# A change to a kernel

A Trainium2 kernel in Tile for eight cores. Each change is traced through the code before it is run; then its result is given, and at the end why.

## The reference

~~~python
import math
import jax, jax.numpy as jnp
from jax import lax
import numpy as np
D_MODEL = 2048
BATCH = 1
SEQ = 256
DEPTH = 1
CHUNK = 64
Q_BLOCK = 128
CONV_WIDTH = D_MODEL // 2
ATTN_WIDTH = D_MODEL - CONV_WIDTH
CONV_KERNEL = 31
N_HEADS = 8
V_HEAD_DIM = ATTN_WIDTH // N_HEADS
QK_HEAD_DIM = V_HEAD_DIM // 2
D_FF = 5632
N_MOD = 9
IN_WIDTH = 2 * CONV_WIDTH + 3 * ATTN_WIDTH
EPS = 1e-6
NEG_INF = -1e30
kernel_name = 'hybrid_conformer_diffattn_macaron_block'
def rms_norm(x, g):
    xf = x.astype(jnp.float32)
    y = xf * lax.rsqrt(jnp.mean(xf * xf, axis=-1, keepdims=True) + EPS)
    return (y * g.astype(jnp.float32)).astype(x.dtype)
def layer_norm(x, g, b):
    xf = x.astype(jnp.float32)
    mu = jnp.mean(xf, axis=-1, keepdims=True)
    xc = xf - mu
    y = xc * lax.rsqrt(jnp.mean(xc * xc, axis=-1, keepdims=True) + EPS)
    return (y * g.astype(jnp.float32) + b.astype(jnp.float32)).astype(x.dtype)
def modulate(h, shift, scale):
    return h * (1 + scale) + shift
def swiglu(h, w_gate, w_up, w_down):
    return (jax.nn.silu(h @ w_gate) * (h @ w_up)) @ w_down
def alibi_slopes():
    return 2.0 ** (-8.0 * (jnp.arange(N_HEADS, dtype=jnp.float32) + 1.0) / N_HEADS)
def lambda_init_fn(layer_idx):
    return 0.8 - 0.6 * math.exp(-0.3 * layer_idx)
def conformer_conv(u, b_in, w_dw, b_dw, ln_g, ln_b):
    u = u + b_in
    a, g = jnp.split(u, 2, axis=-1)
    v = a * jax.nn.sigmoid(g)
    v = lax.conv_general_dilated(
        v, w_dw[:, None, :], window_strides=(1,),
        padding=[(CONV_KERNEL - 1, 0)],
        dimension_numbers=('NWC', 'WIO', 'NWC'),
        feature_group_count=CONV_WIDTH) + b_dw
    return jax.nn.silu(layer_norm(v, ln_g, ln_b))
def diff_attention(q, k, v, lam, subln_g, lam_init):
    B, S = q.shape[0], q.shape[1]
    n_blk = S // Q_BLOCK
    scale = QK_HEAD_DIM ** -0.5
    slopes = alibi_slopes()
    k_pos = jnp.arange(S)
    k_chunk = k_pos // CHUNK
    q_blocks = q.reshape(B, n_blk, Q_BLOCK, N_HEADS, 2, QK_HEAD_DIM).transpose(1, 0, 2, 3, 4, 5)
    def block(args):
        q_blk, i = args
        q_pos = i * Q_BLOCK + jnp.arange(Q_BLOCK)
        s = jnp.einsum('bqhmd,bkhmd->bhmqk', q_blk, k).astype(jnp.float32) * scale
        dist = jnp.abs(q_pos[:, None] - k_pos[None, :]).astype(jnp.float32)
        allowed = k_chunk[None, :] <= (q_pos // CHUNK)[:, None]
        s = jnp.where(allowed, s - slopes[None, :, None, None, None] * dist, NEG_INF)
        p = jax.nn.softmax(s, axis=-1)
        a = p[:, :, 0] - lam * p[:, :, 1]
        return jnp.einsum('bhqk,bkhe->bqhe', a.astype(v.dtype), v)
    o = lax.map(block, (q_blocks, jnp.arange(n_blk)))
    o = o.transpose(1, 0, 2, 3, 4).reshape(B, S, N_HEADS, V_HEAD_DIM)
    o = rms_norm(o, subln_g) * (1.0 - lam_init)
    return o.reshape(B, S, ATTN_WIDTH)
def setup_float32(seed: int = 0) -> dict:
    key = jax.random.key(0)
    ks = jax.random.split(key, 26)
    f32 = jnp.float32
    D, L = D_MODEL, DEPTH
    def nrm(k, shape, std):
        return jax.random.normal(k, shape, f32) * std
    return {
        'x': nrm(ks[0], (BATCH, SEQ, D), 1.0),
        'c': nrm(ks[1], (BATCH, D), 1.0),
        'w_ada': nrm(ks[2], (L, D, N_MOD * D), 0.5 * D ** -0.5),
        'b_ada': nrm(ks[3], (L, N_MOD * D), 0.01),
        'g_pre': 1.0 + nrm(ks[4], (L, 3, D), 0.02),
        'g_post': 1.0 + nrm(ks[5], (L, 3, D), 0.02),
        'w_ffn1_gate': nrm(ks[6], (L, D, D_FF), D ** -0.5),
        'w_ffn1_up': nrm(ks[7], (L, D, D_FF), D ** -0.5),
        'w_ffn1_down': nrm(ks[8], (L, D_FF, D), D_FF ** -0.5),
        'w_in': nrm(ks[9], (L, D, IN_WIDTH), D ** -0.5),
        'b_in_conv': nrm(ks[10], (L, 2 * CONV_WIDTH), 0.02),
        'w_dw': nrm(ks[11], (L, CONV_KERNEL, CONV_WIDTH), CONV_KERNEL ** -0.5),
        'b_dw': nrm(ks[12], (L, CONV_WIDTH), 0.02),
        'conv_ln_g': 1.0 + nrm(ks[13], (L, CONV_WIDTH), 0.02),
        'conv_ln_b': nrm(ks[14], (L, CONV_WIDTH), 0.02),
        'lam_q1': nrm(ks[15], (L, QK_HEAD_DIM), 0.1),
        'lam_k1': nrm(ks[16], (L, QK_HEAD_DIM), 0.1),
        'lam_q2': nrm(ks[17], (L, QK_HEAD_DIM), 0.1),
        'lam_k2': nrm(ks[18], (L, QK_HEAD_DIM), 0.1),
        'subln_g': 1.0 + nrm(ks[19], (L, V_HEAD_DIM), 0.02),
        'w_out': nrm(ks[20], (L, CONV_WIDTH + ATTN_WIDTH, D), (CONV_WIDTH + ATTN_WIDTH) ** -0.5),
        'w_ffn2_gate': nrm(ks[21], (L, D, D_FF), D ** -0.5),
        'w_ffn2_up': nrm(ks[22], (L, D, D_FF), D ** -0.5),
        'w_ffn2_down': nrm(ks[23], (L, D_FF, D), D_FF ** -0.5),
    }
def reference_float32(x, c, w_ada, b_ada, g_pre, g_post, w_ffn1_gate, w_ffn1_up, w_ffn1_down,
              w_in, b_in_conv, w_dw, b_dw, conv_ln_g, conv_ln_b,
              lam_q1, lam_k1, lam_q2, lam_k2, subln_g, w_out,
              w_ffn2_gate, w_ffn2_up, w_ffn2_down):
    B, S = x.shape[0], x.shape[1]
    split_pts = [2 * CONV_WIDTH, 2 * CONV_WIDTH + ATTN_WIDTH, 2 * CONV_WIDTH + 2 * ATTN_WIDTH]
    for l in range(DEPTH):
        lam_init = lambda_init_fn(l)
        mod = (jax.nn.silu(c) @ w_ada[l] + b_ada[l])[:, None, :]
        sh1, sc1, gt1, sh2, sc2, gt2, sh3, sc3, gt3 = jnp.split(mod, N_MOD, axis=-1)
        h = modulate(rms_norm(x, g_pre[l, 0]), sh1, sc1)
        x = x + 0.5 * gt1 * rms_norm(swiglu(h, w_ffn1_gate[l], w_ffn1_up[l], w_ffn1_down[l]), g_post[l, 0])
        h = modulate(rms_norm(x, g_pre[l, 1]), sh2, sc2)
        proj = h @ w_in[l]
        u_conv, q, k, v = jnp.split(proj, split_pts, axis=-1)
        y_conv = conformer_conv(u_conv, b_in_conv[l], w_dw[l], b_dw[l], conv_ln_g[l], conv_ln_b[l])
        q = q.reshape(B, S, N_HEADS, 2, QK_HEAD_DIM)
        k = k.reshape(B, S, N_HEADS, 2, QK_HEAD_DIM)
        v = v.reshape(B, S, N_HEADS, V_HEAD_DIM)
        lam = (jnp.exp(jnp.sum(lam_q1[l].astype(jnp.float32) * lam_k1[l].astype(jnp.float32)))
               - jnp.exp(jnp.sum(lam_q2[l].astype(jnp.float32) * lam_k2[l].astype(jnp.float32)))
               + lam_init)
        y_attn = diff_attention(q, k, v, lam, subln_g[l], lam_init)
        y_mix = jnp.concatenate([y_conv, y_attn], axis=-1) @ w_out[l]
        x = x + gt2 * rms_norm(y_mix, g_post[l, 1])
        h = modulate(rms_norm(x, g_pre[l, 2]), sh3, sc3)
        x = x + 0.5 * gt3 * rms_norm(swiglu(h, w_ffn2_gate[l], w_ffn2_up[l], w_ffn2_down[l]), g_post[l, 2])
    return x
_drawn_inputs = setup_float32
def setup_float32(seed=0):
    import zlib
    import numpy as np
    out = dict(_drawn_inputs(seed))
    spreads = {}
    factors = {'b_ada': 3.969,
     'g_pre': 6.218,
     'g_post': 7.78,
     'b_in_conv': 22.445,
     'b_dw': 8.0,
     'conv_ln_g': 36.788,
     'conv_ln_b': 37.711,
     'lam_q1': 4.996,
     'lam_k1': 6.773,
     'lam_q2': 5.318,
     'lam_k2': 8.0,
     'subln_g': 34.344}
    for name, (base, spread) in spreads.items():
        noise = np.random.default_rng([zlib.crc32(name.encode()), seed]).standard_normal(out[name].shape)
        drawn = base * np.exp(spread * noise) if base else spread * noise
        out[name] = __import__('jax').numpy.asarray(drawn.astype(out[name].dtype))
    for name, factor in factors.items():
        out[name] = (out[name] * factor).astype(out[name].dtype)
    return out
def setup_inputs():
    return {k: jnp.asarray(v).astype(jnp.bfloat16) for k, v in setup_float32(0).items()}
def reference(**inputs):
    out = reference_float32(**{k: v.astype(jnp.float32) for k, v in inputs.items()})
    return jax.tree.map(lambda v: v.astype(jnp.bfloat16), out)
~~~

## The kernel

This version passes the check below. Parts that the changes do not touch are left out, as marked.

~~~python
import numpy as np
import concourse.bass as bass
import concourse.tile as tile
from concourse import mybir
from concourse.masks import make_identity
BF = mybir.dt.bfloat16
F16 = mybir.dt.float16
F32 = mybir.dt.float32
I32 = mybir.dt.int32
AF = mybir.ActivationFunctionType
ALU = mybir.AluOpType
AX = mybir.AxisListType
GROUPS = [list(range(8))]
ALL8 = ("core_a", "core_b", "hbm")
D = 2048
KT = 16
SEQ = 256
FF = 704
EPS = 1e-6
NEG = -1e30
NH = 2
TG = SEQ // NH
TO = TG // 8
LAM_INIT = 0.8 - 0.6
LOOKAHEAD = 5
LAG = 4
def input_shard_spec():
    return {
# ... lines 29 to 39 left out
        "conv_ln_b": (None, ALL8),
    }
def kernel(tc: tile.TileContext, ins: dict, outs: list) -> None:
    import contextlib
    nc = tc.nc
    pid = nc.partition_id()
    ET = mybir.EngineType
    with contextlib.ExitStack() as es:
        es.enter_context(nc.allow_low_precision("bf16 operands"))
        es.enter_context(nc.allow_non_contiguous_dma(reason="small vectors"))
        es.enter_context(tc.manual_schedule(engines={ET.PE, ET.Activation, ET.DVE, ET.Pool, ET.SP}))
        _body(tc, nc, es, pid, ins, outs[0])
def _body(tc, nc, es, pid, ins, out):
    cp = es.enter_context(tc.sbuf_pool(name="const", bufs=1))
# ... lines 54 to 56 left out
    wk = es.enter_context(tc.sbuf_pool(name="work", bufs=1))
    wk2 = es.enter_context(tc.sbuf_pool(name="work2", bufs=2))
# ... lines 59 to 62 left out
    def stps():
        return pst.tile([128, 512], F32, name="st")
    def trps(dt=BF):
        return pst.tile([128, 1024], dt, name="tr", tag="st")
    loads = []
    def load(dst, src):
        i = nc.sync.dma_start(out=dst, in_=src)
        if len(loads) >= LOOKAHEAD:
            tc.add_manual_dep(i.ins, loads[-LOOKAHEAD].ins.name,
                              mybir.DependencyInfo(mybir.DependencyClass.Sync, mybir.DependencyReason.DATA),
                              reason="bounded DMA queue")
        loads.append(i)
    ada_w = {}
    def load_ada(i):
        t = wap.tile([128, 2, D], BF, name="ada")
        for j in range(2):
            for q in range(2):
                load(t[:, j, q * 1024:(q + 1) * 1024],
                     ins["w_ada"][0, j * 128:(j + 1) * 128, i * D + q * 1024:i * D + (q + 1) * 1024])
        ada_w[i] = t
    def load_gu(l):
        res = []
        for kt in range(KT):
# ... lines 86 to 93 stand in the diff
        for q in range(2):
            for i in range(6):
                n = 128 if i < 5 else 64
                load(res[i][0:n, q * 1024:(q + 1) * 1024], ins[f"w_ffn{l}_down"][0, i * 128:i * 128 + n, q * 1024:(q + 1) * 1024])
        return res
    stc = cp.tile([2, 128], BF, name="stc")
    nc.sync.dma_start(out=stc[:], in_=ins["c"][0].rearrange("(j p) -> j p", p=128))
    load_ada(1)
    load_ada(0)
    xs = []
    xt = cp.tile([128, 2, D], BF, name="xt", tag="xt")
    for i in range(2):
        t = xt[:, i, :]
        for q in range(2):
            load(t[:, q * 1024:(q + 1) * 1024], ins["x"][0, i * 128:(i + 1) * 128, q * 1024:(q + 1) * 1024])
        xs.append(t)
    stA = cp.tile([96, 128], BF, name="stA")
    nc.scalar.dma_start(out=stA[0:48, :], in_=ins["g_pre"][0].rearrange("l (k p) -> (l k) p", p=128))
    nc.scalar.dma_start(out=stA[48:96, :], in_=ins["g_post"][0].rearrange("l (k p) -> (l k) p", p=128))
    stB = cp.tile([128, 128], BF, name="stB")
# ... lines 114 to 120 stand in the diff
    nc.vector.memset(ones_d[:], 1.0 / D)
    ones_v = cp.tile([128, 128], BF, name="ones_v")
    nc.vector.memset(ones_v[:], 1.0 / 128.0)
    ones_f = cp.tile([128, 128], F32, name="ones_f")
    nc.vector.memset(ones_f[:], 1.0)
    ones_c = cp.tile([128, 1], F32, name="ones_c")
    nc.vector.memset(ones_c[:], 1.0 / 1024.0)
    nc.vector.memset(wd_tail[64:128, :], 0.0)
    at = []
    for g in range(NH):
        t = cp.tile([128, 6, TG], BF, name=f"at{g}")
        nc.vector.memset(t[64:128, 5, :], 0.0)
        at.append(t)
    ps = trps()
# ... lines 135 to 142 stand in the diff
    gpp = cp.tile([128, 96], F32, name="gpp")
    bada = cp.tile([128, 144], F32, name="bada")
    ps = trps()
    nc.tensor.transpose(ps[:, 0:96], stA[:, :], ident[0:96, 0:96])
    nc.vector.tensor_copy(gpp[:], ps[:, 0:96])
    ps = trps()
# ... lines 149 to 169 stand in the diff
        nstream[0] += 1
        return tc.collective(replica_groups=GROUPS, shared_outs=outs, sems=sems, stream=f"s{nstream[0] % 14}")
    def ada_send(ids):
        n = len(ids)
        part = cp.tile([128, n * 16], F32, name=f"adap{ids[0]}")
        rec = cp.tile([128, 8, n * 16], F32, name=f"adar{ids[0]}")
        with coll([rec[:]], 1) as cc:
            ps = stps()
            for a, i in enumerate(ids):
                w = ada_w[i]
                for m in range(16):
                    for j in range(2):
                        nc.tensor.matmul(ps[:, (a * 16 + m) * 2:(a * 16 + m) * 2 + 2], lhsT=w[:, j, m * 128:(m + 1) * 128],
                                         rhs=cT[:, j, :], start=j == 0, stop=j == 1)
            nc.vector.tensor_reduce(part[:], ps[:, 0:n * 32].rearrange("p (f u) -> p f u", u=2), AX.X, ALU.add)
            inc = cc.remote_dma_broadcast_einops(rec[:], part[:], remote_sem=cc.sems[0], repeat="R p f -> S p R f")
            cc.wait_inc(cc.sems[0], inc, acquire=[rec[:]])
        return ids, rec
    def ada_recv(pending):
        ids, rec = pending
        n = len(ids)
        res = cp.tile([128, n * 16], F32, name=f"adas{ids[0]}")
        nc.vector.tensor_reduce(res[:], rec[:].rearrange("p r f -> p f r"), AX.X, ALU.add)
        for a, i in enumerate(ids):
            m = cp.tile([128, 16], F32, name=f"mod{i}")
            nc.vector.tensor_add(m[:], res[:, a * 16:(a + 1) * 16], bada[:, i * 16:(i + 1) * 16])
            mod[i] = m
    def scale_vec(i, l):
        t = cp.tile([128, 16], F32, name=f"A{l}")
        nc.vector.scalar_tensor_tensor(t[:], mod[i][:], 1.0, gpp[:, l * 16:(l + 1) * 16], ALU.add, ALU.mult)
        return t
    def gate_vec(i, l, f):
        t = cp.tile([128, 16], F32, name=f"G{l}")
        nc.vector.scalar_tensor_tensor(t[:], mod[i][:], f, gpp[:, 48 + l * 16:48 + (l + 1) * 16], ALU.mult, ALU.mult)
        return t
    h1 = cp.tile([128, KT, SEQ], F16, name="h1", tag="h1")
    def x_stats(i):
# ... lines 207 to 214 stand in the diff
    def x_mod(i, dg, q):
        ps = mmps()
        for k in range(4):
            kt = q * 4 + k
            nc.tensor.matmul(ps[:, k * 128:(k + 1) * 128], lhsT=xs[i][:, kt * 128:(kt + 1) * 128], rhs=dg[:], start=True, stop=True)
        yield
        for k in range(4):
            kt = q * 4 + k
            dst = h1[:, kt, i * 128:(i + 1) * 128]
            if k % 2:
                nc.scalar.activation(dst, ps[:, k * 128:(k + 1) * 128], AF.Identity, bias=S1[:, kt:kt + 1], scale=A1[:, kt:kt + 1])
            else:
                nc.vector.tensor_scalar(dst, ps[:, k * 128:(k + 1) * 128], A1[:, kt:kt + 1], S1[:, kt:kt + 1], ALU.mult, ALU.add)
        yield
    pend = ada_send([1, 0])
    dg0 = x_stats(0)
# ... lines 231 to 242 stand in the diff
    load_ada(4)
    load_ada(3)
    def gu_tiles():
        return [mmps() for _ in range(3)]
    def gu_step(wg, pts, h, g, kt):
        for i in range(5):
            for a in range(2):
                c = (i % 2) * 256 + a * 128
                nc.tensor.matmul(pts[i // 2][:, c:c + 128], lhsT=wg[kt][:, a, i * 128:(i + 1) * 128], rhs=h(kt, g),
                                 start=kt == 0 and c == 0, stop=kt == KT - 1, skip_group_check=True)
    def gu_tail(wg, pts, h, g):
        for kt in range(KT):
            for a in range(2):
# ... lines 256 to 272 stand in the diff
                nc.tensor.matmul(ps, lhsT=wd[i][:, m * 128:(m + 1) * 128], rhs=at[g][:, i, :], start=i == 0, stop=i == 5)
        return contract
    def scatter(recs, contract, scale, g):
        rec = wk.tile([128, 2, 8, 8 * TO], BF, name=f"rr{g}")
        recs[g] = rec
        for c in range(2):
            snd = wk2.tile([128, 8, 8, TO], BF, name=f"snd{g}")
            with coll([rec[:, c]], 1) as cc:
                for b in range(2):
                    ps = mmps()
                    for mm in range(4):
                        contract(ps[:, mm * 128:(mm + 1) * 128], c * 8 + b * 4 + mm)
                    src = ps[:].rearrange("p (m s t) -> p s m t", m=4, s=8)
                    if b:
# ... lines 287 to 294 stand in the diff
            yield
    def bt(v):
        return v[:].unsqueeze(2).to_broadcast([128, KT, TO])
    def bk(v):
        return v[:].unsqueeze(1).to_broadcast([128, KT, TO])
    def mean_sq(src_sq):
        ps = stps()
        for kt in range(KT):
            nc.tensor.matmul(ps[:, 0:TO], lhsT=ones_d[:], rhs=src_sq[:, kt, :], start=kt == 0, stop=kt == KT - 1)
        return rstd_of(ps[:, 0:TO], TO, "t")
    xres = []
    def residual(rec, g, G):
        yps = stps()
        for c in range(2):
            for r in range(8):
                nc.tensor.matmul(yps[:, c * 8 * TO:(c + 1) * 8 * TO], lhsT=ident[:], rhs=rec[:, c, r, :], start=r == 0, stop=r == 7)
        y3 = yps[:, 0:KT * TO].rearrange("p (k t) -> p k t", t=TO)
        sq = wk2.tile([128, KT, TO], BF, name="sq")
        nc.scalar.activation(sq[:], y3, AF.Square)
        t1 = wk2.tile([128, KT, TO], F32, name="t1")
        nc.vector.tensor_mul(t1[:], y3, bt(G))
        yield
        r = mean_sq(sq)
        nc.vector.tensor_mul(t1[:], t1[:], bk(r))
        nc.vector.tensor_add(xres[g][:], xres[g][:], t1[:])
        yield
    def next_h(hout, g, A, S):
        xr = xres[g]
        sq = wk2.tile([128, KT, TO], BF, name="sq")
        nc.scalar.activation(sq[:], xr[:], AF.Square)
        t1 = wk2.tile([128, KT, TO], F32, name="t1")
        nc.vector.tensor_mul(t1[:], xr[:], bt(A))
        yield
        r = mean_sq(sq)
        nc.vector.tensor_mul(t1[:], t1[:], bk(r))
        hs = wk2.tile([128, KT, TO], F16, name="hs")
        nc.vector.tensor_add(hs[:], t1[:], bt(S))
        hr = wk.tile([128, 2, 8, 8 * TO], F16, name=f"hr{g}")
        with coll([hr[:]], 2) as cc:
            for c in range(2):
                inc = cc.remote_dma_broadcast_einops(
                    hr[:, c], hs[:, c * 8:(c + 1) * 8, :].rearrange("p k t -> p (k t)"),
                    remote_sem=cc.sems[c], repeat="R p f -> S p R f")
                cc.wait_inc(cc.sems[c], inc, acquire=[hr[:, c]])
        v = hr[:].rearrange("p c r (k t) -> p c k r t", t=TO)
        hout[g] = lambda kt: v[:, kt // 8, kt % 8]
        yield
    def chain(*gens):
        for x in gens:
            yield from x
    def step(gen, n=1):
        for _ in range(n):
            next(gen, None)
# ... lines 348 to 353 stand in the diff
        gu_step(wg1, ptA, hh, 0, kt)
    for q in range(4):
        drain(x_mod(1, dg1, q))
# ... lines 357 to 413 stand in the diff
    pend = ada_send([4, 3])
    w_in = cp.tile([128, KT, 640], BF, name="w_in")
    for b in (1, 0, 2, 3, 4):
        for q in range(4):
            load(w_in[:, q * 4:(q + 1) * 4, b * 128:(b + 1) * 128],
                 ins["w_in"][0, q * 512:(q + 1) * 512, bass.ds(pid * 128 + b * 1024, 128)].rearrange("(k p) c -> p k c", p=128))
    w_o = cp.tile([128, 2, D], BF, name="w_o")
    for q in range(2):
        for b in range(2):
            load(w_o[:, b, q * 1024:(q + 1) * 1024], ins["w_out"][0, bass.ds(pid * 128 + b * 1024, 128), q * 1024:(q + 1) * 1024])
# ... lines 424 to 430 stand in the diff
    step(RA)
    ada_recv(pend)
# ... lines 433 to 463 stand in the diff
    qT = cp.tile([128, SEQ], F16, name="qT")
    kT = cp.tile([128, SEQ], F16, name="kT")
    vT = cp.tile([128, SEQ], BF, name="vT")
    v_tok = cp.tile([128, 2, 128], BF, name="v_tok")
    def proj(ps, b, g):
        for kt in range(KT):
            nc.tensor.matmul(ps, lhsT=w_in[:, kt, b * 128:(b + 1) * 128], rhs=h2[g](kt), start=kt == 0, stop=kt == KT - 1)
    def conv_path(lnr, g):
# ... lines 472 to 483 stand in the diff
            nc.tensor.matmul(pc[:, 0:TG], lhsT=diag[:, k, :], rhs=vpad[:, k + g * TG:k + (g + 1) * TG], start=k == 0, stop=k == 30)
        cv = wk.tile([128, 2, TG], F32, name=f"cv{g}")
        nc.scalar.activation(cv[:, 1, :], pc[:, 0:TG], AF.Square, bias=v_bdw)
        nc.vector.tensor_scalar(cv[:, 0, :], pc[:, 0:TG], v_bdw, None, ALU.add)
        yield
        ps = stps()
        nc.tensor.matmul(ps[0:1, 0:256], lhsT=ones_c[:, 0:1], rhs=cv[:].rearrange("p a t -> p (a t)"), start=True, stop=True)
        lst = wk.tile([1, 256], F32, name=f"lst{g}")
        nc.scalar.copy(lst[:], ps[0:1, 0:256])
        lsr = wk.tile([8, 256], F32, name=f"lsr{g}")
        with coll([lsr[:]], 1) as cc:
            inc = cc.remote_dma_broadcast_einops(lsr[:], lst[:], remote_sem=cc.sems[0], repeat="R p f -> S (R p) f")
            cc.wait_inc(cc.sems[0], inc, acquire=[lsr[:]])
        yield
        ps = stps()
        nc.tensor.matmul(ps[:, 0:256], lhsT=ones_f[0:8, :], rhs=lsr[:], start=True, stop=True)
        mean = wk.tile([128, TG], F32, name="mean")
        nc.scalar.copy(mean[:], ps[:, 0:TG])
        msq = wk.tile([128, TG], F32, name="msq")
        nc.scalar.activation(msq[:], ps[:, 0:TG], AF.Square)
# ... lines 504 to 518 stand in the diff
        tok = slice(g * TG, (g + 1) * TG)
        nk = TG * (g + 1)
        ps = mmps()
        proj(ps[:, 0:128], 2, g)
        proj(ps[:, 128:256], 3, g)
        nc.scalar.copy(qT[:, tok], ps[:, 0:128])
        nc.vector.tensor_copy(kT[:, tok], ps[:, 128:256])
        yield
        ps = mmps()
        proj(ps[:, 0:128], 4, g)
        nc.scalar.copy(vT[:, tok], ps[:, 0:128])
        s = wk2.tile([128, 2, 256], F32, name="s")
        for m in range(2):
            sp = mmps()
            nc.tensor.matmul(sp[:, 0:nk], lhsT=qT[64 * m:64 * m + 64, tok], rhs=kT[64 * m:64 * m + 64, 0:nk], start=True, stop=True)
            nc.vector.scalar_tensor_tensor(s[:, m, 0:nk], sp[:, 0:nk], 0.125, biasm[:, g, 0:nk], ALU.mult, ALU.add)
        pt = trps()
        nc.tensor.transpose(pt[:, 0:128], vT[:, tok], ident[:])
        nc.scalar.copy(v_tok[:, g, :], pt[:, 0:128])
        nmx = wk2.tile([128, 2], F32, name="nmx")
        nc.vector.tensor_reduce(nmx[:], s[:, :, 0:nk], AX.X, ALU.max, negate=True)
        sm = wk2.tile([128, 2], F32, name="sm")
        for m in range(2):
            nc.scalar.activation(s[:, m, 0:nk], s[:, m, 0:nk], AF.Exp, bias=nmx[:, m:m + 1], accum_out=sm[:, m:m + 1])
        rs = wk2.tile([128, 2], F32, name="rs")
        nc.vector.reciprocal(rs[:], sm[:])
        nc.vector.tensor_mul(rs[:, 1:2], rs[:, 1:2], neglam[:])
        nc.vector.tensor_scalar(s[:, 1, 0:nk], s[:, 1, 0:nk], rs[:, 1:2], None, ALU.mult)
        ab = wk2.tile([128, 256], BF, name="ab")
        nc.vector.scalar_tensor_tensor(ab[:, 0:nk], s[:, 0, 0:nk], rs[:, 0:1], s[:, 1, 0:nk], ALU.mult, ALU.add)
        yield
        pt = trps()
        for kb in range(g + 1):
            nc.tensor.transpose(pt[:, kb * 128:(kb + 1) * 128], ab[:, kb * 128:(kb + 1) * 128], ident[:])
        aT = wk2.tile([128, 256], BF, name="aT")
        nc.scalar.copy(aT[:, 0:nk], pt[:, 0:nk])
        yield
# ... lines 556 to 558 left out
        sqo = wk2.tile([128, TG], BF, name="sqo")
        nc.scalar.activation(sqo[:], po[:, 0:128], AF.Square)
        yield
        ps = stps()
        nc.tensor.matmul(ps[:, 0:TG], lhsT=ones_v[:], rhs=sqo[:], start=True, stop=True)
        r = rstd_of(ps[:, 0:TG], TG, "o")
        yat = wk.tile([128, TG], BF, name=f"yat{g}")
        nc.vector.scalar_tensor_tensor(yat[:], po[:, 0:128], v_sub[:, 0:1], r[:], ALU.mult, ALU.mult)
        res[g] = yat
        yield
    ycs, yas = {}, {}
    def mix(g):
        def con_o(ps, m):
            nc.tensor.matmul(ps, lhsT=w_o[:, 1, m * 128:(m + 1) * 128], rhs=yas[g][:], start=True, stop=False)
            nc.tensor.matmul(ps, lhsT=w_o[:, 0, m * 128:(m + 1) * 128], rhs=ycs[g][:], start=False, stop=True)
        return scatter(recs, con_o, 1.0, g)
    cA, aA = conv_path(ycs, 0), attn_path(yas, 0)
    cB, aB = conv_path(ycs, 1), attn_path(yas, 1)
# ... lines 577 to 623 stand in the diff
    ptA = gu_tiles()
    for kt in range(KT):
        gu_step(wg2, ptA, h3f, 0, kt)
        if kt in (3, 6, 8, 10):
            step(RB)
    drain(RB)
    gu_tail(wg2, ptA, h3f, 0)
    swiglu(ptA, 0)
    ptB = gu_tiles()
    for kt in range(KT):
# ... lines 634 to 643 stand in the diff
        nc.vector.tensor_copy(xf[:], xres[g][:])
        ps = trps()
        for q in range(2):
            nc.tensor.transpose(ps[:, q * 128:(q + 1) * 128], xf[:, q * 8:(q + 1) * 8, :].rearrange("p k t -> p (k t)"), ident[:])
        fo = wk2.tile([128, 2, 128], BF, name="fo")
        nc.vector.tensor_copy(fo[:], ps[:, 0:256].rearrange("p (h d) -> p h d", h=2))
        fr = frs[:, g, :]
        with coll([fr], 2) as cc:
            for q in range(2):
                inc = cc.remote_dma_broadcast_einops(fr[:, q * 1024:(q + 1) * 1024], fo[:, q, :], remote_sem=cc.sems[q],
                                                     repeat="R (k t) d -> S (R t) (k d)", sizes=dict(k=8, t=TO))
                cc.wait_inc(cc.sems[q], inc, acquire=[fr[:, q * 1024:(q + 1) * 1024]])
# ... lines 656 to 662 stand in the diff
    drain(dB)
    drain(RA)
    drain(chain(residual(recs[1], 1, G3), finish(1)))
~~~

## The check

Each version is built for the chip and then run in the instruction-level simulator with its race detector on. The run must end, and the outputs must be finite and agree with the reference within bounds. A version can fail by a data race, a semaphore race, a deadlock, NaN or inf, wrong values, a read of memory that it has not written, or a refusal by the build. The simulator fills memory that was never written with NaN and refuses most reads of bytes that still belong to an earlier tile. Tile gives a tile its slot at its first write; tiles of one tag take their slots in the order in which the code first writes them, while other ready work may be reordered; a deadlock over slots is found when the kernel is built.

## Change 1, to the kernel above

~~~diff
--- before.py
+++ after.py
@@ -86,8 +86,12 @@
             t = wgu.tile([128, 2, FF], BF, name="gu")
             for a, n in enumerate(("gate", "up")):
                 load(t[:, a, :], ins[f"w_ffn{l}_{n}"][0, kt * 128:(kt + 1) * 128, :])
+            if smalls:
+                o, i_ = smalls.pop(0)
+                nc.sync.dma_start(out=o, in_=i_)
             res.append(t)
         return res
+    smalls = []
     wd_tail = cp.tile([128, D], BF, name="wd_tail")
     def load_d(l):
         res = [wdp.tile([128, D], BF, name="wd") for _ in range(5)] + [wd_tail]
@@ -114,7 +118,7 @@
     nc.scalar.dma_start(out=stB[:], in_=ins["b_ada"][0, 0:16384].rearrange("(k p) -> k p", p=128))
     stC = cp.tile([16, 128], BF, name="stC")
     nc.scalar.dma_start(out=stC[:], in_=ins["b_ada"][0, 16384:18432].rearrange("(k p) -> k p", p=128))
-    nc.scalar.preload_act_table_set("exp_and_others")
+    nc.scalar.preload_act_table_set("natural_log_exp_and_others")
     ident = cp.tile([128, 128], BF, name="ident")
     make_identity(nc, ident[:])
     ones_d = cp.tile([128, 128], BF, name="ones_d")
@@ -135,8 +139,9 @@
     nc.tensor.transpose(ps[:, 0:2], stc[:, :], ident[0:2, 0:2])
     cT = cp.tile([128, 2, 2], BF, name="cT")
     cth = cp.tile([128, 2], F32, name="cth")
-    nc.scalar.activation(cth[:], ps[:, 0:2], AF.Tanh, scale=0.5)
-    nc.vector.tensor_scalar(cth[:], cth[:], 0.5, 0.5, ALU.mult, ALU.add)
+    nc.scalar.activation(cth[:], ps[:, 0:2], AF.Exp, scale=-1.0)
+    nc.scalar.activation(cth[:], cth[:], AF.Ln, bias=1.0)
+    nc.scalar.activation(cth[:], cth[:], AF.Exp, scale=-1.0)
     nc.vector.tensor_mul(cth[:], cth[:], ps[:, 0:2])
     nc.vector.tensor_copy(cT[:, :, 0], cth[:])
     nc.vector.tensor_sub(cT[:, :, 1], cth[:], cT[:, :, 0])
@@ -149,21 +154,17 @@
     nc.tensor.transpose(ps[:, 0:128], stB[:, :], ident[:, :])
     nc.tensor.transpose(ps[:, 128:144], stC[:, :], ident[0:16, 0:16])
     nc.vector.tensor_copy(bada[:], ps[:, 0:144])
-    def newton(xe, n, name):
-        ti = wk.tile([128, n], I32, name=f"ni_{name}")
-        nc.vector.tensor_scalar(ti[:], xe.bitcast(I32), 1, None, ALU.arith_shift_right)
-        y = wk.tile([128, n], F32, name=f"ny_{name}")
-        nc.vector.tensor_scalar(y[:].bitcast(I32), ti[:], -1.0, float(0x5F3759DF), ALU.mult, ALU.add)
-        t = wk.tile([128, n], F32, name=f"nt_{name}")
-        for _ in range(2):
-            nc.vector.tensor_mul(t[:], y[:], y[:])
-            nc.vector.scalar_tensor_tensor(t[:], t[:], -0.5, xe, ALU.mult, ALU.mult)
-            nc.vector.scalar_tensor_tensor(y[:], t[:], 1.5, y[:], ALU.add, ALU.mult)
+    epsv = cp.tile([128, 1], F32, name="epsv")
+    nc.vector.memset(epsv[:], EPS)
+    def rstd_of(ms, n, name, scale=1.0):
+        y = wk2.tile([128, n], F32, name=f"ny_{name}")
+        nc.scalar.activation(y[:], ms, AF.Ln, bias=epsv[:, 0:1], scale=scale)
+        nc.scalar.activation(y[:], y[:], AF.Exp, scale=-0.5)
         return y
-    def rstd_of(ms, n, name):
-        xe = wk.tile([128, n], F32, name=f"nx_{name}")
-        nc.vector.tensor_scalar(xe[:], ms, EPS, None, ALU.add)
-        return newton(xe[:], n, name)
+    def sigmoid(dst, src, bias=None):
+        nc.scalar.activation(dst, src, AF.Exp, scale=-1.0, **({} if bias is None else {"bias": bias}))
+        nc.scalar.activation(dst, dst, AF.Ln, bias=1.0)
+        nc.scalar.activation(dst, dst, AF.Exp, scale=-1.0)
     mod, ada_rec = {}, {}
     nstream = [0]
     def coll(outs, sems):
@@ -207,8 +208,7 @@
         junk = wk.tile([128, D], BF, name="junk", tag=f"rr{i}")
         ss = wk2.tile([128, 1], F32, name="ss")
         nc.scalar.activation(junk[:], xs[i], AF.Square, accum_out=ss[:])
-        nc.vector.tensor_scalar(ss[:], ss[:], 1.0 / D, EPS, ALU.mult, ALU.add)
-        r = newton(ss[:], 1, "x")
+        r = rstd_of(ss[:], 1, "x", scale=1.0 / D)
         dg = wk2.tile([128, 128], F16, name="dg")
         nc.vector.tensor_scalar(dg[:], ident[:], r[:, 0:1], None, ALU.mult)
         return dg
@@ -231,12 +231,34 @@
     xm = [x_mod(0, dg0, q) for q in range(4)]
     for q in range(4):
         next(xm[q])
+    dg1 = x_stats(1)
     ada_recv(pend)
     A1 = scale_vec(1, 0)
     S1 = mod[0]
     for q in range(4):
         next(xm[q])
-    dg1 = x_stats(1)
+    def small(out, in_):
+        smalls.append((out, in_))
+    NV = 37
+    stD = cp.tile([NV, 128], BF, name="stD")
+    small(out=stD[0:31, :], in_=ins["w_dw"][0])
+    small(out=stD[31:32, :], in_=ins["b_dw"][:, :])
+    small(out=stD[32:33, :], in_=ins["conv_ln_g"][:, :])
+    small(out=stD[33:34, :], in_=ins["conv_ln_b"][:, :])
+    small(out=stD[34:35, :], in_=ins["subln_g"][:, :])
+    small(out=stD[35:36, :], in_=ins["b_in_conv"][:, bass.ds(pid * 128, 128)])
+    small(out=stD[36:37, :], in_=ins["b_in_conv"][:, bass.ds(pid * 128 + 1024, 128)])
+    lamt = cp.tile([1, 4, 64], BF, name="lamt")
+    for i, n in enumerate(("lam_q1", "lam_k1", "lam_q2", "lam_k2")):
+        small(out=lamt[:, i, :], in_=ins[n][:, :])
+    slopes = np.repeat((2.0 ** -(np.arange(8, dtype=np.float32) + 1.0))[:, None], 128, axis=1).astype(np.float32)
+    slope_d = nc.inline_tensor(slopes, name="slopes")
+    slope = cp.tile([128, 1], F32, name="slope")
+    small(out=slope[:], in_=slope_d[bass.ds(pid, 1), :].rearrange("o p -> p o"))
+    pick = (np.arange(128)[None, :, None] == np.arange(8)[:, None, None] * TO + np.arange(TO)[None, None, :]).astype(np.float32)
+    pick_d = nc.inline_tensor(pick.reshape(8 * 128, TO), name="picks")
+    pickf = cp.tile([128, TO], F32, name="pickf")
+    small(out=pickf[:], in_=pick_d[bass.ds(pid * 128, 128), :])
     wg1 = load_gu(1)
     load_ada(2)
     wd1 = load_d(1)
@@ -256,17 +278,19 @@
                 nc.tensor.matmul(pts[2][64 * a:64 * a + 64, 256:384], lhsT=wg[kt][:, a, 640:704], rhs=h(kt, g),
                                  start=False, stop=kt == KT - 1, skip_group_check=True)
     def swiglu(pts, g):
-        for b in range(3):
-            n = 2 if b < 2 else 1
-            v = pts[b][:].rearrange("p (i a t) -> p i a t", i=2, a=2)
+        for b in range(4):
+            n = (2, 2, 1, 1)[b]
+            np_ = 64 if b == 3 else 128
+            if b < 3:
+                v = pts[b][:].rearrange("p (i a t) -> p i a t", i=2, a=2)
+                gate, up = v[:, 0:n, 0, :], v[:, 0:n, 1, :]
+            else:
+                gate, up = pts[2][0:64, 256:384].unsqueeze(1), pts[2][64:128, 256:384].unsqueeze(1)
             th = wk2.tile([128, 2, TG], F32, name="th")
-            nc.scalar.activation(th[:, 0:n, :], v[:, 0:n, 0, :], AF.Tanh, scale=0.5)
-            nc.vector.scalar_tensor_tensor(th[:, 0:n, :], th[:, 0:n, :], 1.0, v[:, 0:n, 0, :], ALU.add, ALU.mult)
-            nc.vector.tensor_mul(at[g][:, 2 * b:2 * b + n, :], th[:, 0:n, :], v[:, 0:n, 1, :])
-        th = wk2.tile([128, 2, TG], F32, name="th")
-        nc.scalar.activation(th[0:64, 0, :], pts[2][0:64, 256:384], AF.Tanh, scale=0.5)
-        nc.vector.scalar_tensor_tensor(th[0:64, 0, :], th[0:64, 0, :], 1.0, pts[2][0:64, 256:384], ALU.add, ALU.mult)
-        nc.vector.tensor_mul(at[g][0:64, 5, :], th[0:64, 0, :], pts[2][64:128, 256:384])
+            t = th[0:np_, 0:n, :]
+            sigmoid(t, gate)
+            nc.vector.tensor_mul(t, t, gate)
+            nc.vector.tensor_mul(at[g][0:np_, 2 * b - (b == 3):2 * b - (b == 3) + n, :], t, up)
     def down(wd, g):
         def contract(ps, m):
             for i in range(6):
@@ -287,8 +311,7 @@
                         nc.scalar.activation(snd[:, :, 4 * b:4 * b + 4], src, AF.Copy, scale=scale)
                     else:
                         nc.vector.tensor_scalar(snd[:, :, 4 * b:4 * b + 4], src, scale, None, ALU.mult)
-                        if c == 0:
-                            yield
+                        yield
                 inc = cc.remote_dma_broadcast_einops(rec[:, c], snd[:].rearrange("p s m t -> p s (m t)"),
                                                      remote_sem=cc.sems[0], rearrange="R p S f -> S p R f")
                 cc.wait_inc(cc.sems[0], inc, acquire=[rec[:, c]])
@@ -348,6 +371,54 @@
     def drain(gen):
         for _ in gen:
             pass
+    def middle_prep():
+        sel = cp.tile([128, TO], BF, name="sel")
+        nc.vector.tensor_copy(sel[:], pickf[:])
+        for g in range(NH):
+            xr = cp.tile([128, KT, TO], F32, name=f"xr{g}")
+            ps = stps()
+            for kt in range(KT):
+                nc.tensor.matmul(ps[:, kt * TO:(kt + 1) * TO], lhsT=xs[g][:, kt * 128:(kt + 1) * 128], rhs=sel[:], start=True, stop=True)
+            nc.vector.tensor_copy(xr[:], ps[:, 0:KT * TO].rearrange("p (k t) -> p k t", t=TO))
+            xres.append(xr)
+        biasm = cp.tile([128, 2, 256], F32, name="biasm")
+        nc.gpsimd.iota(biasm[:], pattern=[[128, 2], [-1, 256]], base=0, channel_multiplier=1,
+                       allow_small_or_imprecise_dtypes=True)
+        nc.scalar.activation(biasm[:], biasm[:], AF.Abs)
+        nslope = cp.tile([128, 1], F32, name="nslope")
+        nc.vector.tensor_scalar(nslope[:], slope[:], -1.0, None, ALU.mult)
+        nc.vector.tensor_scalar(biasm[:], biasm[:], nslope[:, 0:1], None, ALU.mult)
+        nc.vector.memset(biasm[0:64, 0, 64:256], NEG)
+        nc.vector.memset(biasm[0:64, 1, 192:256], NEG)
+        ps = trps()
+        nc.tensor.transpose(ps[:, 0:NV], stD[:, :], ident[0:NV, 0:NV])
+        svec = cp.tile([128, NV], F32, name="svec")
+        nc.vector.tensor_copy(svec[:], ps[:, 0:NV])
+        v_wdw, v_bdw, v_lng, v_lnb = svec[:, 0:31], svec[:, 31:32], svec[:, 32:33], svec[:, 33:34]
+        v_bina, v_bing = svec[:, 35:36], svec[:, 36:37]
+        v_sub = cp.tile([128, 1], F32, name="v_sub")
+        nc.vector.tensor_scalar(v_sub[:], svec[:, 34:35], 1.0 - LAM_INIT, None, ALU.mult)
+        v_bingn = cp.tile([128, 1], F32, name="v_bingn")
+        nc.vector.tensor_scalar(v_bingn[:], v_bing, -1.0, None, ALU.mult)
+        lp = cp.tile([1, 2, 64], F32, name="lp")
+        nc.vector.tensor_mul(lp[:], lamt[:, 0:4:2, :], lamt[:, 1:4:2, :])
+        ls = cp.tile([1, 2], F32, name="ls")
+        nc.vector.tensor_reduce(ls[:], lp[:], AX.X, ALU.add)
+        nc.scalar.activation(ls[:], ls[:], AF.Exp)
+        lam1 = cp.tile([1, 1], F32, name="lam1")
+        nc.vector.tensor_sub(lam1[:], ls[:, 0:1], ls[:, 1:2])
+        nc.vector.tensor_scalar(lam1[:], lam1[:], LAM_INIT, None, ALU.add)
+        ps = stps()
+        nc.tensor.matmul(ps[:, 0:1], lhsT=ones_f[0:1, :], rhs=lam1[:], start=True, stop=True)
+        neglam = cp.tile([128, 1], F32, name="neglam")
+        nc.vector.tensor_scalar(neglam[:], ps[:, 0:1], -1.0, None, ALU.mult)
+        diag = cp.tile([128, 31, 128], BF, name="diag", tag="xt")
+        for k in range(31):
+            if k % 2:
+                nc.scalar.mul(diag[:, k, :], ident[:], v_wdw[:, k:k + 1])
+            else:
+                nc.vector.tensor_scalar(diag[:, k, :], ident[:], v_wdw[:, k:k + 1], None, ALU.mult)
+        return v_bdw, v_lng, v_lnb, v_bina, v_bingn, v_sub, neglam, biasm, diag
     hh = lambda kt, g: h1[:, kt, g * TG:(g + 1) * TG]
     ptA = gu_tiles()
     for kt in range(4):
@@ -357,57 +428,21 @@
     ptB = None
     for kt in range(4, KT):
         gu_step(wg1, ptA, hh, 0, kt)
+        if kt == KT - 1:
+            v_bdw, v_lng, v_lnb, v_bina, v_bingn, v_sub, neglam, biasm, diag = middle_prep()
         if kt >= 4 + LAG:
             if ptB is None:
                 ptB = gu_tiles()
             gu_step(wg1, ptB, hh, 1, kt - 4 - LAG)
     gu_tail(wg1, ptA, hh, 0)
     swiglu(ptA, 0)
-    NV = 37
-    stD = cp.tile([NV, 128], BF, name="stD")
-    nc.scalar.dma_start(out=stD[0:31, :], in_=ins["w_dw"][0])
-    nc.scalar.dma_start(out=stD[31:32, :], in_=ins["b_dw"][:, :])
-    nc.scalar.dma_start(out=stD[32:33, :], in_=ins["conv_ln_g"][:, :])
-    nc.scalar.dma_start(out=stD[33:34, :], in_=ins["conv_ln_b"][:, :])
-    nc.scalar.dma_start(out=stD[34:35, :], in_=ins["subln_g"][:, :])
-    nc.scalar.dma_start(out=stD[35:36, :], in_=ins["b_in_conv"][:, bass.ds(pid * 128, 128)])
-    nc.scalar.dma_start(out=stD[36:37, :], in_=ins["b_in_conv"][:, bass.ds(pid * 128 + 1024, 128)])
-    lamt = cp.tile([1, 4, 64], BF, name="lamt")
-    for i, n in enumerate(("lam_q1", "lam_k1", "lam_q2", "lam_k2")):
-        nc.scalar.dma_start(out=lamt[:, i, :], in_=ins[n][:, :])
-    slopes = np.repeat((2.0 ** -(np.arange(8, dtype=np.float32) + 1.0))[:, None], 128, axis=1).astype(np.float32)
-    slope_d = nc.inline_tensor(slopes, name="slopes")
-    slope = cp.tile([128, 1], F32, name="slope")
-    nc.scalar.dma_start(out=slope[:], in_=slope_d[bass.ds(pid, 1), :].rearrange("o p -> p o"))
-    pick = (np.arange(128)[None, :, None] == np.arange(8)[:, None, None] * TO + np.arange(TO)[None, None, :]).astype(np.float32)
-    pick_d = nc.inline_tensor(pick.reshape(8 * 128, TO), name="picks")
-    pickf = cp.tile([128, TO], F32, name="pickf")
-    nc.scalar.dma_start(out=pickf[:], in_=pick_d[bass.ds(pid * 128, 128), :])
-    sel = cp.tile([128, TO], BF, name="sel")
-    nc.vector.tensor_copy(sel[:], pickf[:])
-    for g in range(NH):
-        xr = cp.tile([128, KT, TO], F32, name=f"xr{g}")
-        ps = stps()
-        for kt in range(KT):
-            nc.tensor.matmul(ps[:, kt * TO:(kt + 1) * TO], lhsT=xs[g][:, kt * 128:(kt + 1) * 128], rhs=sel[:], start=True, stop=True)
-        nc.vector.tensor_copy(xr[:], ps[:, 0:KT * TO].rearrange("p (k t) -> p k t", t=TO))
-        xres.append(xr)
-    biasm = cp.tile([128, 2, 256], F32, name="biasm")
-    nc.gpsimd.iota(biasm[:], pattern=[[128, 2], [-1, 256]], base=0, channel_multiplier=1,
-                   allow_small_or_imprecise_dtypes=True)
-    nc.scalar.activation(biasm[:], biasm[:], AF.Abs)
-    nslope = cp.tile([128, 1], F32, name="nslope")
-    nc.vector.tensor_scalar(nslope[:], slope[:], -1.0, None, ALU.mult)
-    nc.vector.tensor_scalar(biasm[:], biasm[:], nslope[:, 0:1], None, ALU.mult)
-    nc.vector.memset(biasm[0:64, 0, 64:256], NEG)
-    nc.vector.memset(biasm[0:64, 1, 192:256], NEG)
     for kt in range(KT - 4 - LAG, KT):
         gu_step(wg1, ptB, hh, 1, kt)
     gu_tail(wg1, ptB, hh, 1)
     swiglu(ptB, 1)
     pend = ada_send([2])
     recs = {}
-    dA = scatter(recs, down(wd1, 0), 0.5, 0)
+    dA = scatter(recs, down(wd1, 0), 1.0, 0)
     drain(dA)
     ada_recv(pend)
     G1 = gate_vec(2, 0, 0.5)
@@ -424,7 +459,7 @@
     for i in (5, 7, 6):
         load_ada(i)
     wg2 = load_gu(2)
-    dB = scatter(recs, down(wd1, 1), 0.5, 1)
+    dB = scatter(recs, down(wd1, 1), 1.0, 1)
     step(dB)
     step(dB)
     RA = residual(recs[0], 0, G1)
@@ -433,31 +468,10 @@
     A2, S2 = scale_vec(4, 1), mod[3]
     h2 = {}
     RA = chain(RA, next_h(h2, 0, A2, S2))
-    drain(dB)
+    step(dB)
+    step(RA, 2)
+    step(dB)
     drain(RA)
-    ps = trps()
-    nc.tensor.transpose(ps[:, 0:NV], stD[:, :], ident[0:NV, 0:NV])
-    svec = cp.tile([128, NV], F32, name="svec")
-    nc.vector.tensor_copy(svec[:], ps[:, 0:NV])
-    v_wdw, v_bdw, v_lng, v_lnb = svec[:, 0:31], svec[:, 31:32], svec[:, 32:33], svec[:, 33:34]
-    v_bina, v_bing = svec[:, 35:36], svec[:, 36:37]
-    v_sub = cp.tile([128, 1], F32, name="v_sub")
-    nc.vector.tensor_scalar(v_sub[:], svec[:, 34:35], 1.0 - LAM_INIT, None, ALU.mult)
-    v_bingh = cp.tile([128, 1], F32, name="v_bingh")
-    nc.vector.tensor_scalar(v_bingh[:], v_bing, 0.5, None, ALU.mult)
-    lp = cp.tile([1, 2, 64], F32, name="lp")
-    nc.vector.tensor_mul(lp[:], lamt[:, 0:4:2, :], lamt[:, 1:4:2, :])
-    ls = cp.tile([1, 2], F32, name="ls")
-    nc.vector.tensor_reduce(ls[:], lp[:], AX.X, ALU.add)
-    nc.scalar.activation(ls[:], ls[:], AF.Exp)
-    lam1 = cp.tile([1, 1], F32, name="lam1")
-    nc.vector.tensor_sub(lam1[:], ls[:, 0:1], ls[:, 1:2])
-    nc.vector.tensor_scalar(lam1[:], lam1[:], LAM_INIT, None, ALU.add)
-    ps = stps()
-    nc.tensor.matmul(ps[:, 0:1], lhsT=ones_f[0:1, :], rhs=lam1[:], start=True, stop=True)
-    neglam = cp.tile([128, 1], F32, name="neglam")
-    nc.vector.tensor_scalar(neglam[:], ps[:, 0:1], -1.0, None, ALU.mult)
-    diag = cp.tile([128, 31, 128], BF, name="diag", tag="xt")
     RB = chain(residual(recs[1], 1, G1), next_h(h2, 1, A2, S2))
     vpad = cp.tile([128, 30 + SEQ], BF, name="vpad")
     nc.vector.memset(vpad[:, 0:30], 0.0)
@@ -472,12 +486,11 @@
         ps = mmps()
         proj(ps[:, 0:128], 1, g)
         th = wk2.tile([128, 2, TG], F32, name="th")
-        nc.scalar.activation(th[:, 0, :], ps[:, 0:128], AF.Tanh, bias=v_bingh[:, 0:1], scale=0.5)
+        sigmoid(th[:, 0, :], ps[:, 0:128], bias=v_bingn[:, 0:1])
         yield
         ps = mmps()
         proj(ps[:, 0:128], 0, g)
-        nc.vector.tensor_scalar(th[:, 1, :], ps[:, 0:128], v_bina, 0.5, ALU.add, ALU.mult)
-        nc.vector.scalar_tensor_tensor(vpad[:, 30 + g * TG:30 + (g + 1) * TG], th[:, 0, :], 1.0, th[:, 1, :], ALU.add, ALU.mult)
+        nc.vector.scalar_tensor_tensor(vpad[:, 30 + g * TG:30 + (g + 1) * TG], ps[:, 0:128], v_bina, th[:, 0, :], ALU.add, ALU.mult)
         yield
         pc = mmps()
         for k in range(31):
@@ -504,15 +517,14 @@
         cn = wk.tile([128, TG], F32, name="cn")
         nc.vector.tensor_sub(cn[:], cv[:, 0, :], mean[:])
         nc.vector.tensor_sub(msq[:], ps[:, TG:256], msq[:])
-        nc.vector.tensor_scalar(msq[:], msq[:], 0.0, EPS, ALU.max, ALU.add)
-        r = newton(msq[:], TG, "o")
+        nc.vector.tensor_scalar(msq[:], msq[:], 0.0, None, ALU.max)
+        r = rstd_of(msq[:], TG, "o")
         nc.vector.tensor_mul(cn[:], cn[:], r[:])
         nc.vector.tensor_scalar(cn[:], cn[:], v_lng, v_lnb, ALU.mult, ALU.add)
         th = wk2.tile([128, 2, TG], F32, name="th")
-        nc.scalar.activation(th[:, 0, :], cn[:], AF.Tanh, scale=0.5)
-        nc.vector.tensor_scalar(cn[:], cn[:], 0.5, None, ALU.mult)
+        sigmoid(th[:, 0, :], cn[:])
         ycv = wk.tile([128, TG], BF, name=f"ycv{g}")
-        nc.vector.scalar_tensor_tensor(ycv[:], th[:, 0, :], 1.0, cn[:], ALU.add, ALU.mult)
+        nc.vector.tensor_mul(ycv[:], th[:, 0, :], cn[:])
         lnr[g] = ycv
         yield
     def attn_path(res, g):
@@ -577,47 +589,47 @@
     step(cA)
     step(RB)
     step(cA)
-    for k in range(31):
-        if k % 2:
-            nc.scalar.mul(diag[:, k, :], ident[:], v_wdw[:, k:k + 1])
-        else:
-            nc.vector.tensor_scalar(diag[:, k, :], ident[:], v_wdw[:, k:k + 1], None, ALU.mult)
-    step(RB)
+    step(RB, 2)
     step(aA)
-    step(RB)
     step(RB)
     step(aA)
     step(cA)
-    step(cB)
+    pend5 = ada_send([5])
     step(cA)
     step(aA)
     step(cB)
-    step(aA)
-    step(aB)
+    pend7 = ada_send([7, 6])
+    load_ada(8)
+    wd2 = load_d(2)
     step(aA)
     step(cB)
+    step(aA)
+    step(cA)
+    step(aB)
+    ada_recv(pend5)
+    G2 = gate_vec(5, 1, 1.0)
+    oA = mix(0)
+    step(oA, 2)
+    step(aB)
+    step(oA, 2)
+    step(cB)
+    step(cB)
+    ada_recv(pend7)
+    A3, S3 = scale_vec(7, 2), mod[6]
+    step(aB)
+    step(aB)
+    RA = residual(recs[0], 0, G2)
+    step(RA)
     step(aB)
     step(cB)
-    step(cA)
-    oA = mix(0)
-    drain(oA)
-    step(aB, 3)
-    step(cB)
-    pend = ada_send([5])
-    load_ada(8)
-    wd2 = load_d(2)
-    ada_recv(pend)
-    G2 = gate_vec(5, 1, 1.0)
+    step(RA)
     oB = mix(1)
+    h3 = {}
+    RA = next_h(h3, 0, A3, S3)
+    step(RA)
     step(oB, 2)
-    pend = ada_send([7, 6])
-    ada_recv(pend)
-    A3, S3 = scale_vec(7, 2), mod[6]
-    h3 = {}
-    RA = chain(residual(recs[0], 0, G2), next_h(h3, 0, A3, S3))
     step(RA)
     drain(oB)
-    drain(RA)
     RB = chain(residual(recs[1], 1, G2), next_h(h3, 1, A3, S3))
     frs = cp.tile([128, NH, D], BF, name="frs", tag="h1")
     h3f = lambda kt, g: h3[g](kt)
@@ -634,10 +646,10 @@
         gu_step(wg2, ptB, h3f, 1, kt)
     gu_tail(wg2, ptB, h3f, 1)
     swiglu(ptB, 1)
-    pend = ada_send([8])
-    dA = scatter(recs, down(wd2, 0), 0.5, 0)
+    pend8 = ada_send([8])
+    dA = scatter(recs, down(wd2, 0), 1.0, 0)
     drain(dA)
-    ada_recv(pend)
+    ada_recv(pend8)
     G3 = gate_vec(8, 2, 0.5)
     def finish(g):
         xf = wk2.tile([128, KT, TO], BF, name="xf")
@@ -656,7 +668,7 @@
         for q in range(2):
             nc.sync.dma_start(out=out[0, g * TG:(g + 1) * TG, q * 1024:(q + 1) * 1024], in_=fr[:, q * 1024:(q + 1) * 1024])
         yield
-    dB = scatter(recs, down(wd2, 1), 0.5, 1)
+    dB = scatter(recs, down(wd2, 1), 1.0, 1)
     step(dB, 2)
     RA = chain(residual(recs[0], 0, G3), finish(0))
     step(RA)
~~~

### Trace

1. Hunks in order.
 - `load_gu` pops one pair from `smalls` per `kt`, on the SP queue.
 - The preloaded table set becomes `natural_log_exp_and_others`.
 - `cth` is built by Exp, Ln, Exp.
 - `newton` goes. `rstd_of` (tag `ny_*`, now in `wk2`, with `epsv`) and `sigmoid` arrive.
 - `x_stats` uses `rstd_of`, and `dg1` is made earlier.
 - The small loads become thirteen queued pairs (`stD`, `lamt`, `slope`, `pickf`).
 - `swiglu` has four trips through `th`, and the scatter scale goes from 0.5 to 1.0.
 - `scatter` yields in both trips.
 - `middle_prep` holds `sel`, `xr*`, `biasm`, `svec`, `neglam` and `diag` (tag `xt`), and is called at kt = 15.
 - The conv path uses `sigmoid` twice, with `v_bingn`.
 - The middle schedule is reordered, with `pend5`, `pend7` and `pend8`.

2. Are all small loads issued before use? Pairs: seven into `stD`, four into `lamt`, one `slope`, one `pickf`, so 13. `wg1 = load_gu(1)` runs after they are appended and pops at kt = 0, ..., 12; trips 13 to 15 find the list empty. `middle_prep` stands after `gu_step(wg1, ptA, hh, 0, 15)`, whose weights come later on the same SP queue than every small. Each reader depends on its tile's own DMA. `load_gu(2)` finds nothing left. `stD` rows 0 to 36 are all written, so the transpose of `NV` = 37 rows reads no empty row.

3. Does `diag` overwrite `xt` too early? In `middle_prep` the matmuls with `lhsT=xs[g][:, kt * 128:(kt + 1) * 128]` come before `diag`'s first write, and `x_mod(1, dg1, q)` ran before kt = 4. The last readers of `xt` are therefore earlier PE work that depends on nothing after `diag`, so the slot wait is met. PSUM inside it comes from `stps`/`trps` only, each evacuated at once, while `ptA` and `ptB` come from `mmps`. No cycle forms there.

4. `dg1 = x_stats(1)` before `ada_recv(pend)`: it needs `xs[1]`, `ident` and `epsv`. `ss`, `ny_x` and `dg` have two `wk2` slots, so `dg0` and `dg1` are both held. `rstd_of(..., scale=1.0 / D)` gives (ss/D + EPS)^-0.5, the old value. The `[128,1]` bias is written by `nc.vector.memset(epsv[:], EPS)` before any use.

5. `swiglu`, by trip. b = 0 writes columns 0:2 of `at[g]`, b = 1 columns 2:4, b = 2 column 4:5 with n = 1. b = 3 gives 2·3 − 1 = 5, so 5:6 on partitions 0 to 63. There `t` is `th[0:64, 0:1, :]`, gate is `[64, 1, 128]`, and up comes from PSUM partitions 64 to 127. Each `tensor_mul` has one PSUM and one SBUF tensor, so the Trainium skill's PSUM rule of one PSUM tensor input per VectorE instruction is kept. The old product was 2·silu·up and took 0.5 in the scatter; the new one is silu·up and takes 1.0, at all four FFN scatters.

6. Does the new yield leave a collective open across another collective? `scatter` now yields mid c = 0, after c = 0, mid c = 1, after c = 1. `dB`: two steps close c = 0; the third opens c = 1; `step(RA, 2)` then runs the residual's second half and the first half of `next_h`, neither of which has a `coll`; `step(dB)` closes it, and `drain(RA)` opens the broadcast afterwards. `oA` moves two steps at a time, closing each context. `oB` does two, then `next_h`'s second half, then the drain. No other collective is opened inside an open one.

7. Generator counts. `conv_path` and `attn_path` each show five yields.
 - `RB` takes 1 + 2 + 1 = 4 steps, and the fourth sets `h2[1]` before the first `cB`.
 - `cA`: two, then one, one, one, and the fifth sets `ycs[0]` before `mix(0)`.
 - `aA`: steps 1 to 5 all precede `mix(0)`.
 - `aB`: 1 before `oA`, 2 between its halves, 3 and 4 after `ada_recv(pend7)`, 5 after the first residual step.
 - `cB`: 1 and 2 early, 3 and 4 after `oA`, 5 before `mix(1)`.
 - `RA` for G2 does both halves before being replaced by `next_h`.

 Names are ready when read: `G2` after `ada_recv(pend5)`, `A3` after `ada_recv(pend7)`. `th` from `cB`'s first step survives to its second, with no third `th` between. The left-out lines 556 to 558 hold the `po` matmul; nothing is claimed about them.

8. Conv gate: `sigmoid(th[:, 0, :], ps[:, 0:128], bias=v_bingn[:, 0:1])` is exp(−g − b), then ln(1 + ·), then exp(−·); right sign. The next line forms (a + b_a)·sigmoid. Algebra holds.

9. Range of `sigmoid`: does Exp(−x) stay finite? Its first instruction writes Exp(−x) in fp32, which overflows above about 88.7.
 - FFN gate: `g_pre` is about 6.2 times a unit-RMS row, modulated, against weights of std D^-0.5, so std near 6.5. Five sigma is about 33, and exp(33) is near 2e14. Finite.
 - Conv gate g has the same std with a bias of about 0.45. Finite.
 - `c` has unit size. Finite.
 - Layer norm: `conv_ln_g` is multiplied by 36.788, so about 36.8. `cn` = z·36.8 + b, with b of std about 0.75.

10. Following the last case: z is a normalised channel value, 1024 channels by 256 tokens, 262144 values. cn < −88.7 needs z below about −2.4. For a near-normal spread that is about 0.8 per cent, some two thousand values over all cores. For z = −3, cn is about −110 and Exp(110) is +inf. `nc.vector.tensor_scalar(cn[:], cn[:], v_lng, v_lnb, ALU.mult, ALU.add)` puts no clamp between. The old form was Tanh(0.5·cn), bounded by 1, so the passing code never met this.

11. What becomes of the inf? Ln(inf + 1) is +inf if the function carries it, and Exp(−inf) is 0, as the Trainium skill's ScalarE page gives for exp. Then `ycv` = 0·cn, finite and close to the true silu. The output would be right if infinities are tolerated; the Trainium skill does not state Ln at +inf. On the way, `th` does hold inf in both conv halves, on data that any schedule meets. Large cn > 0 is harmless: Exp gives 0, Ln(1) gives 0, Exp(0) gives 1.

12. Other values: softmax subtracts its maximum; `lam` sums have std near 2.7, so Exp is finite; `msq` is clamped at 0 before Ln with EPS as bias, so Ln sees at least 1e-6. Space shrinks, as `ni_`, `nx_` and `nt_` go against one extra `ny_` slot.

13. Weighing: loads, slots, generators, collectives and algebra close. What remains is infinity in the layer-norm sigmoid, certain on these inputs and independent of order. Whether it ends the run hangs on infinity on the way being counted as failure, which the check's "NaN or inf" suggests. The forecast is inf at Exp(−cn) in `conv_path`, with a pass as the alternative, through the final Exp that maps it back to 0.

Verdict before the run: it produces NaN or inf (chance of passing: 35 in 100).

### Result

The version produced NaN or inf.

~~~text
concourse.bass_interp.WorkerFailure: Worker process crashed during simulation: 1 (exit code 1), 3 (exit code 1), 4 (exit code 1), 6 (exit code 1), 7 (exit code 1), 8 (exit code 1)
Worker 1 raised bass_rust.NonfiniteError: dt.float32@cn_1964_set:[[128, 128], [1, 128]]_acted has 183 nonfinite elements, 1.116943359375%
(The other workers' errors are in this exception's `raised`, and on stderr.)
~~~

## Trying a fix

Steps 9 and 10 found this: 183 of the 16384 values that `Exp` makes from `cn` are nonfinite, 1.117 per cent against the forecast 0.8. A repair can bound `cn` below for that exponential alone; the other gates stay finite by step 9.

~~~diff
--- before.py
+++ after.py
@@ -523,5 +523,6 @@
         nc.vector.tensor_scalar(cn[:], cn[:], v_lng, v_lnb, ALU.mult, ALU.add)
         th = wk2.tile([128, 2, TG], F32, name="th")
-        sigmoid(th[:, 0, :], cn[:])
+        nc.vector.tensor_scalar(th[:, 1, :], cn[:], -40.0, None, ALU.max)
+        sigmoid(th[:, 0, :], th[:, 1, :])
         ycv = wk.tile([128, TG], BF, name=f"ycv{g}")
         nc.vector.tensor_mul(ycv[:], th[:, 0, :], cn[:])
~~~

The exponential now peaks near exp(40), about 2.4e17, so its logarithm and the last exponential stay finite. Below -40 the factor is about 4e-18, and its product with an unclamped `cn` is negligible. The clamp uses the idle half of `th`, so space and slots do not change. The remaining risk is a later fault in the reordered collectives or FFN2, which this run may not have reached. A pass is likelier than not. Chance of passing: 80 in 100.

The patched version passed the check.

The run confirms that flooring the exponential's input clears the report, and that the reordered schedule behind it passes on these inputs; the patched version was not run on a chip. It cures the fault and keeps the whole change, at the price of one more VectorE instruction per conv half. The calls in `swiglu`, the conv gate and the `cth` lines still have no floor: "finite by step 9" is an estimate for these inputs, and larger ones would need it there too.

## Why change 1 failed

The rule: an fp32 exponential overflows above about 88.7, and the check stops at that infinity where the activation makes it, even if later instructions would map it back to 0. The passing kernel took `AF.Tanh` of half of `cn`, which is bounded by 1, so it needed no floor on its argument.

On a chip only the checker objects, as far as the printed evidence shows: the Trainium skill's ScalarE page gives exp(-inf) as 0, so Ln(inf) = inf would lead to the right value; what Ln returns at +inf was not run.

The trace in hindsight. Steps 9 to 11 decided it.

Step 12 is false in one number: "`lam` sums have std near 2.7" holds only for the first pair. The second is 0.5318 x 0.8 x 8, about 3.4. Exp stays finite.

The result settles step 13's doubt: an infinity on the way counts as failure. The message alone does not show step 11's "both conv halves", since it names one tile. Step 9's gate spreads are estimates; the patched version passed with those gates unclamped, which bears out that they stay finite on these inputs. Step 7 set aside the left-out `po` lines. No second fault appeared in the patched version.

To carry over. When a bounded function such as Tanh is replaced by Exp and Ln, bound every argument from the input scales, such as a layer-norm gain near 37, and look for a clamp before the Exp.
